# A change to a kernel

A Trainium2 kernel in raw Bass. Each change is traced through the code before it is run; then its result is given, and at the end why.

## The inputs

From the reference program:

~~~python
D_MODEL = 1024
BATCH = 1
SEQ = 512
DEPTH = 1
DEC_BATCH = 8
DEC_SEQ = 4
PAST_LEN = 4096
PAGE_SIZE = 128
MIX_W = D_MODEL
HEAD_DIM = 64
RET_HEADS = (MIX_W // 2) // HEAD_DIM
RET_W = RET_HEADS * HEAD_DIM
MOBA_HEADS = (MIX_W - RET_W) // HEAD_DIM
MOBA_W = MOBA_HEADS * HEAD_DIM
RET_CHUNK = 128
MOBA_BLOCK = 256
MOBA_TOPK = 3
MOBA_Q_CHUNK = 16
D_FF = -(-8 * D_MODEL // (3 * 256)) * 256
ROPE_BASE = 10000.0
NORM_EPS = 1e-6
IN_COLS = 4 * RET_W + 3 * MOBA_W
SPLITS = (RET_W, 2 * RET_W, 3 * RET_W, 4 * RET_W, 4 * RET_W + MOBA_W, 4 * RET_W + 2 * MOBA_W)
kernel_name = 'hybrid_retention_moba_adaln_step'
_drawn_inputs = setup_inputs
def setup_inputs(seed: int = 0) -> dict:
    key = jax.random.key(seed)
    ks = jax.random.split(key, 24)
    f32 = jnp.float32
    n_pages = PAST_LEN // PAGE_SIZE
    n_pool = (DEC_BATCH * n_pages * 5) // 4
    def nrm(k, shape, s):
        return jax.random.normal(k, shape, f32) * s
    page_table = jax.random.permutation(ks[6], n_pool)[:DEC_BATCH * n_pages].reshape(DEC_BATCH, n_pages).astype(jnp.int32)
    return {
        'x_prompt': nrm(ks[0], (BATCH, SEQ, D_MODEL), 1.0),
        'x_sample': nrm(ks[1], (DEC_BATCH, DEC_SEQ, D_MODEL), 1.0),
        'cache_k': nrm(ks[2], (DEPTH, n_pool, PAGE_SIZE, MOBA_HEADS, HEAD_DIM), 1.0),
        'cache_v': nrm(ks[3], (DEPTH, n_pool, PAGE_SIZE, MOBA_HEADS, HEAD_DIM), 1.0),
        'state_ret': nrm(ks[4], (DEPTH, DEC_BATCH, RET_HEADS, HEAD_DIM, HEAD_DIM), 0.3),
        'page_table': page_table,
        'c_prompt': nrm(ks[5], (BATCH, D_MODEL), 1.0),
        'c_sample': nrm(ks[7], (DEC_BATCH, D_MODEL), 1.0),
        'norm1_w': 1.0 + nrm(ks[8], (DEPTH, D_MODEL), 0.05),
        'norm2_w': 1.0 + nrm(ks[9], (DEPTH, D_MODEL), 0.05),
        'final_w': 1.0 + nrm(ks[10], (D_MODEL,), 0.05),
        'w_mod': nrm(ks[11], (DEPTH, D_MODEL, 6 * D_MODEL), 0.5 * D_MODEL ** -0.5),
        'b_mod': nrm(ks[12], (DEPTH, 6 * D_MODEL), 0.01),
        'w_in': nrm(ks[13], (DEPTH, D_MODEL, IN_COLS), D_MODEL ** -0.5),
        'ret_gn_w': 1.0 + nrm(ks[14], (DEPTH, RET_W), 0.05),
        'moba_norm_w': 1.0 + nrm(ks[15], (DEPTH, MOBA_W), 0.05),
        'w_out': nrm(ks[16], (DEPTH, MIX_W, D_MODEL), MIX_W ** -0.5),
        'w_gate': nrm(ks[17], (DEPTH, D_MODEL, D_FF), D_MODEL ** -0.5),
        'w_up': nrm(ks[18], (DEPTH, D_MODEL, D_FF), D_MODEL ** -0.5),
        'w_down': nrm(ks[19], (DEPTH, D_FF, D_MODEL), D_FF ** -0.5),
    }
def setup_inputs(seed=0):
    import zlib
    import numpy as np
    out = dict(_drawn_inputs(seed))
    spreads = {}
    factors = {'norm2_w': 3.696, 'ret_gn_w': 8.0, 'moba_norm_w': 5.166}
    for name, (base, spread) in spreads.items():
        noise = np.random.default_rng([zlib.crc32(name.encode()), seed]).standard_normal(out[name].shape)
        drawn = base * np.exp(spread * noise) if base else spread * noise
        out[name] = jnp.asarray(drawn.astype(out[name].dtype))
    for name, factor in factors.items():
        out[name] = (out[name] * factor).astype(out[name].dtype)
    return out
~~~

## The kernel

This version passes the check below. Parts that the changes do not touch are left out, as marked.

~~~python
from contextlib import ExitStack
import numpy as np
import concourse.bass as bass
from concourse import mybir
F32, F32R, I32 = mybir.dt.float32, mybir.dt.float32r, mybir.dt.int32
ALU, ACT, AX = mybir.AluOpType, mybir.ActivationFunctionType, mybir.AxisListType
P = 128
DM = 1024
T = 512
NB_SEQ, TS = 8, 4
S = NB_SEQ * TS
HD = 64
H = 8
HP = H // 2
W = H * HD
# ... lines 16 to 29 left out
CHUNK = 256
NIN = (4 * W + 3 * W) // CHUNK
NMOD = 6 * DM // CHUNK
RQ, RK, RV, RG, MQ, MK, MV = (W // P * i for i in range(7))
# ... lines 34 to 98 left out
def decoder_step(nc, x_prompt, x_sample, cache_k, cache_v, state_ret, page_table, c_prompt, c_sample,
# ... lines 100 to 104 left out
    def sem(name):
        return persist.enter_context(nc.semaphore(name))
    def allocator(stack):
        return lambda name, shape, dt=F32: stack.enter_context(nc.sbuf_tensor(name, shape, dt))
    sb = allocator(persist)
    ct = sb("ct", [P, NC])
    def C(name):
        at, shape = where[name]
        n = int(np.prod(shape[1:]))
        v = ct[:shape[0], at:at + n]
        return v.rearrange("p (a b) -> p a b", a=shape[1]) if len(shape) == 3 else v
    ident, ones = C("ident"), C("ones")
# ... lines 117 to 121 left out
    stage = [sb(f"stage{i}", [P, T]) for i in range(2)]
# ... lines 123 to 129 left out
    dense = ExitStack()
    tmp = allocator(dense)
    raw = [tmp(f"raw{i}", [P, KT, CHUNK]) for i in range(2)]
    whi = [tmp(f"whi{i}", [P, KT, P], F32R) for i in range(2)]
    wlo = [tmp(f"wlo{i}", [P, KT, P], F32R) for i in range(2)]
# ... lines 135 to 140 stand in the diff
    sb2 = allocator(mid)
    zs = sb2("zs", [S, NIN * CHUNK])
    cT = sb2("cT", [P, KT, 32])
    sm = sb2("sm", [P, 960])
    mst = sb2("mst", [P, P])
    era1 = ExitStack()
    tmp = allocator(era1)
    zT = tmp("zT", [P, 28, T])
    era1a = ExitStack()
    tmp = allocator(era1a)
# ... lines 151 to 155 left out
    era1a.close()
    era1b = ExitStack()
    tmp = allocator(era1b)
    rvtok = tmp("rvtok", [P, TT, W])
    mvtok = tmp("mvtok", [P, TT, W])
    scr = tmp("scr", [P, 7, T])
    sst = tmp("sst", [P, 4, HD])
    era1b.close()
    sq_ret = Kb[2][:, :].rearrange("p (i w) -> p i w", i=TT)
    sq_moba = Kb[3][:, :].rearrange("p (i w) -> p i w", i=TT)
    rettok = zT[:, RV:RV + 4, :]
    mobatok = zT[:, MV:MV + 4, :]
    era1.close()
# ... lines 169 to 177 stand in the diff
    pe_x = tmp("pe_x", [P, NGRP, P])
    pT = tmp("pT", [P, NGRP, P])
    qbb = tmp("qbb", [P, W // 32, S])
    kbb = tmp("kbb", [P, W // 32, S])
# ... lines 182 to 192 stand in the diff
    era2.close()
    mid.close()
    era3 = ExitStack()
    tmp = allocator(era3)
    x2T = tmp("x2T", [P, KT, T])
# ... lines 198 to 200 left out
    tmp = allocator(era3a)
    xP2 = tmp("xP2", [P, TT, DM])
    gmod = tmp("gmod", [S, DM])
    rb = tmp("rb", [P, T])
# ... lines 205 to 207 left out
    tmp = allocator(era3b)
# ... lines 209 to 212 left out
    tmp = allocator(era4)
# ... lines 214 to 218 left out
    bank = [persist.enter_context(nc.psum_tensor(f"bank{i}", [P, 512], F32)) for i in range(8)]
    s_ident = sem("ident_loaded")
    s_const, s_x, s_xs, s_c = sem("const_loaded"), sem("x_loaded"), sem("xs_loaded"), sem("c_loaded")
# ... lines 222 to 227 left out
    s_ss, s_sev = sem("sample_done"), sem("sample_evicted+2")
    s_md, s_mt, s_wm = sem("mod_chunk_done"), sem("gain_ready"), sem("mod_w_loaded")
    s_mev, s_mtp, s_mp = sem("mod_copied+2"), sem("mod_turned+1"), sem("mod_pair_kept+1")
# ... lines 231 to 233 left out
    s_xst, s_hs = sem("xs_turned"), sem("asT_ready")
    s_vt1, s_vt2 = sem("values_turned"), sem("values_copied")
    s_qk, s_sc, s_nm, s_p = sem("moba_qk"), sem("moba_scores"), sem("moba_negmax"), sem("moba_probs+1")
# ... lines 237 to 243 stand in the diff
    s_srot, s_sqt, s_sqe, s_sa = sem("s_rotated"), sem("s_qk_turned"), sem("s_qkT"), sem("s_scores")
# ... lines 245 to 250 stand in the diff
    s_v = [sem(f"v_loaded{i}") for i in range(8)]
    s_kt, s_lg, s_own, s_s1 = sem("k_turned"), sem("logits+2"), sem("own_logits"), sem("block_sums")
    s_gt, s_mx, s_mxt, s_rm = sem("gates"), sem("part_max"), sem("part_max_turned"), sem("row_max")
# ... lines 254 to 293 left out
        step(NB_SEQ, 0, head=False)
    block = persist.enter_context(nc.Block())
    @block.sync
    def _(sp):
        def store(dst, src):
            sp.dma_start(dst, src).then_inc(s_out, 16)
# ... lines 300 to 302 left out
        sp.sem_inc(s_rs, 16)
# ... lines 304 to 315 left out
        sp.dma_start(ct[:, P:], const[:, P:]).then_inc(s_const, 16)
        with sp.Fori(1, NMA // 2) as i:
            for u in range(2):
                sp.wait_ge(s_md, 2 * i + u - 1)
                chunk(u, w_mod_v, bass.ds((2 * i + u) * CHUNK, CHUNK))
        for u in range(2):
            sp.wait_ge(s_md, NMA - 1 + u)
            chunk(u, w_in_v, slice(u * CHUNK, (u + 1) * CHUNK))
        def mod_beside(n):
            sp.dma_start(rawm[:, :, :], w_mod_v[:, :, bass.ds((NMA + n) * CHUNK, CHUNK)]).then_inc(s_wm, 16)
        mod_beside(0)
        with sp.Fori(1, NIN // 2) as i:
            for u in range(2):
                sp.wait_ge(s_ss, 2 * i + u - 1)
                chunk(u, w_in_v, bass.ds((2 * i + u) * CHUNK, CHUNK))
                sp.wait_ge(s_md, NMA + 2 * i + u - 1)
                mod_beside(2 * i + u - 1)
        sp.wait_ge(s_md, NMA + NIN - 1)
        mod_beside(NIN - 1)
        for u in range(2):
            sp.wait_ge(s_ss, NIN - 1 + u)
            chunk(u, w_mod_v, slice((NMA + NIN + u) * CHUNK, (NMA + NIN + u + 1) * CHUNK))
        sp.wait_ge(s_vt2, 4)
        sp.dma_start(k_prompt[0, 0].rearrange("(i p) h d -> p i (h d)", p=P), scr[:, 0:4, :]).then_inc(s_kst, 16)
        sp.wait_ge(s_vt2, 8)
        sp.dma_start(v_prompt[0, 0].rearrange("(i p) h d -> p i (h d)", p=P), mvtok[:, :, :]).then_inc(s_vst, 16)
        sp.wait_ge(s_sev, NIN + 2)
        store(k_sample[0].rearrange("b t h d -> (b t) (h d)"), zs[:, 5 * W:6 * W])
        store(v_sample[0].rearrange("b t h d -> (b t) (h d)"), zs[:, 6 * W:7 * W])
        cv = cache_v[0].rearrange("n p h d -> n p (h d)")
        sp.wait_ge(s_ss, NIN)
        for s in range(8):
            r = sp.value_load(pt[0:1, s:s + 1], min_val=0, max_val=cv.shape[0] - 1)
            sp.dma_start(VB[s][:, :], cv[bass.ds(r, 1), :, :].rearrange("a p c -> (a p) c")).then_inc(s_v[s], 16)
# ... lines 350 to 356 stand in the diff
        with sp.Fori(1, NB_SEQ * NPAGE // 8) as i:
            for s in range(8):
                r = sp.value_load(pt[0:1, bass.ds(i * 8 + s, 1)], min_val=0, max_val=cv.shape[0] - 1)
                sp.wait_ge(s_vd, i * 8 + s - 7)
                sp.dma_start(VB[s][:, :], cv[bass.ds(r, 1), :, :].rearrange("a p c -> (a p) c")).then_inc(s_v[s], 16)
        for u in range(2):
            sp.wait_ge(s_lg, NGRP * NB_SEQ + 2)
            sp.wait_ge(s_md, NMOD - 1 + u)
# ... lines 365 to 399 left out
    def _(pool):
        pool.wait_ge(s_idx, 1)
        pool.wait_ge(s_ss, NIN)
# ... lines 403 to 408 stand in the diff
                pool.tensor_copy(kix[u][:, :], kidx[:, bass.ds(4 * i + u, 1)])
                pool.drain()
                pool.indirect_dma_start(Kb[u][:, :], None, ck, bass.IndirectOffsetOnAxis(kix[u][:, :], 0)).then_inc(s_k[u], 16)
    @block.scalar
    def _(act):
        for s in (s_p, s_pte):
            act.sem_inc(s, 1)
        act.sem_inc(s_le, 2)
        act.sem_inc(s_roc, 1)
        act.sem_inc(s_mev, 2)
        act.wait_ge(s_c, 32)
        act.activation(crow[:, :], crow[:, :], ACT.Silu).then_inc(s_silu, 1)
        def keep_mod(pair, e):
            act.wait_ge(s_md, 2 * pair + e + 1)
            act.wait_ge(s_mtp, pair + 1)
# ... lines 424 to 429 left out
        for i in range(TT):
            act.activation(sq[:, :], xP[:, i, :], ACT.Square, accum_out=st[:, i:i + 1])
            act.drain()
# ... lines 433 to 438 left out
        act.drain()
# ... lines 440 to 446 left out
        def stage_hi(k, n):
            act.wait_ge(s_stg, n + 1)
            act.activation(ahi[:, k, :], stage[k % 2][:, :], ACT.Copy).then_inc(s_hhi, 1)
# ... lines 450 to 461 left out
        def stage_pairs(F, B, pairs, loads, evict):
# ... lines 463 to 471 left out
            if pairs > 1:
                with act.Fori(0, pairs - 1) as i:
                    body(i, False)
            body(pairs - 1, True)
        def evict_z(i, q):
            act.wait_ge(s_ft, 4 * i + q + 3)
            act.activation(zT[:, bass.ds(4 * i + q, 1), :].rearrange("p a t -> p (a t)"), bank[q % 2][:, :], ACT.Copy).then_inc(s_ev, 1)
            if q % 2:
                keep_mod(NMA // 2 + i, q // 2)
# ... lines 481 to 493 stand in the diff
            act.activation(scr[:, 3, :], zT[:, bass.ds(MK + hp, 1), :].rearrange("p a t -> p (a t)"), ACT.Copy)
            act.activation(scr[:, 0, :], zT[:, bass.ds(MQ + hp, 1), :].rearrange("p a t -> p (a t)"), ACT.Copy).then_inc(s_qk, 1)
        def probs(b, u):
            n = (u + 1) * P
            act.wait_ge(s_nm, 4 * b + u + 1)
            act.wait_ge(s_ptp, 4 * b + u + 1)
            act.activation(scr[:, 1, 0:n], bank[5][:, 0:n], ACT.Exp, scale=SCALE,
                           bias=st2[:, 20 + u % 2:21 + u % 2], accum_out=st[:, 16 + u:17 + u]).then_inc(s_p, 1)
        def probs_t(b, u):
            n = (u + 1) * P
            act.wait_ge(s_ptp, 4 * b + u + 2)
            act.wait_ge(s_pv, 4 * b + u + 1)
            act.activation(scr[:, 2, 0:n], bank[6][:, 0:n], ACT.Copy).then_inc(s_pte, 1)
# ... lines 507 to 523 left out
        def step(b, par, head=True, tail=True, rest=True):
# ... lines 525 to 531 left out
                if head and slot in (3, 7):
                    keep_logits(b, slot // 4)
            if head and par == 1:
                act.wait_ge(s_sc, 4 * b + 4)
# ... lines 536 to 542 stand in the diff
        act.wait_ge(s_hn, 1)
        act.activation(sq_ret, rettok, ACT.Square)
        act.wait_ge(s_on, 4 * H + 1)
        act.activation(sq_moba, mobatok, ACT.Square).then_inc(s_hsq, 1)
        act.activation(zT[:, RG:RG + 4, :], zT[:, RG:RG + 4, :], ACT.Silu).then_inc(s_sg, 1)
# ... lines 548 to 561 left out
        for f in range(KT):
# ... lines 563 to 569 left out
            act.activation(stage[f % 2][:, :], x2T[:, f, :], ACT.Square).then_inc(s_sqx, 1)
# ... lines 571 to 578 left out
        act.drain()
# ... lines 580 to 585 left out
        def evict_ffn(i, q):
            act.wait_ge(s_ft, F_FFN + 4 * i + q + 3)
            if q % 2 == 0:
                act.wait_ge(s_fl, 2 * i + q // 2 + 1)
                act.activation(stage[0][:, :], bank[0][:, :], ACT.Silu).then_inc(s_ev, 1)
            else:
                act.wait_ge(s_ev, F_FFN + 4 * i + q + 3)
                act.activation(fhi[:, bass.ds(2 * i + q // 2, 1), :].rearrange("p a t -> p (a t)"), stage[1][:, :], ACT.Copy).then_inc(s_fh, 1)
                act.wait_ge(s_ss, N_FFN + 2 * i + q // 2 + 1)
                act.wait_ge(s_sev, N_FFN + 2 * i + q // 2 + 2)
                act.activation(asm[0:64, 0:64], bank[4 + q // 2][0:64, 0:64], ACT.Silu).then_inc(s_ssl, 1)
# ... lines 597 to 604 left out
        for i in range(TT + 1):
# ... lines 606 to 619 left out
            act.drain().then_inc(s_ysq, 1)
            act.wait_ge(s_yi, i + 1)
            act.activation(st2[0:n, 1:2], st2[0:n, 0:1], ACT.Sqrt).then_inc(s_yr, 1)
    @block.tensor
# ... lines 624 to 630 stand in the diff
        for k in range(KT):
            last = pe.transpose(bank[4][:, k * NSEQ:(k + 1) * NSEQ], crow[:, k * P:(k + 1) * P], ident[0:NSEQ, 0:NSEQ])
        last.then_inc(s_ctp, 1)
        pe.wait_ge(s_vec, 80)
        pe.transpose(bank[5][:, 0:NVEC], vrow[:, :], ident[0:NVEC, 0:NVEC]).then_inc(s_vtp, 1)
        pe.wait_ge(s_ct, 1)
        def mod_chunk(buf, pair, e):
# ... lines 638 to 642 left out
            last.then_inc(s_md, 1)
        def turn_mod(pair):
            pe.wait_ge(s_mp, pair + 1)
            pe.wait_ge(s_mev, 2 * pair + 4)
            pe.transpose(bank[3][:, 0:P], mst[:, :], ident).then_inc(s_mtp, 1)
# ... lines 648 to 653 left out
        pe.wait_ge(s_const, 16)
# ... lines 655 to 686 left out
        def stage_pair(F, N, i, after=None, ready=None, sample_ready=None):
            for q in range(4):
# ... lines 689 to 692 left out
                if q % 2:
                    pe.wait_ge(s_sev, N + 2 * i + q // 2 + 1)
# ... lines 695 to 707 left out
        for u in range(2):
            pe.wait_ge(s_w[u], 16 * (B_MODB + 1))
            mod_chunk(raw[u], NMOD // 2 - 1, u)
        turn_mod(NMOD // 2 - 1)
        pe.wait_ge(s_mp, NMOD // 2 + 1)
        pe.wait_ge(s_ev, 2 * NIN + 2)
        n = 0
        for sec in (MK, MV, RV):
            for j in range(4):
                if n >= 2:
                    pe.wait_ge(s_vt2, n - 1)
                for i in range(TT):
                    last = pe.transpose(bank[2 + n % 2][:, i * P:(i + 1) * P], zT[:, sec + j, i * P:(i + 1) * P], ident)
# ... lines 721 to 745 stand in the diff
            for h2 in range(2):
                r = 64 * h2
                for c in range(TT):
                    last = pe.matmul(bank[6 + h2][:, c * HD:(c + 1) * HD], scr[:, 5 + h2, c * P:(c + 1) * P],
                                     rvtok[:, c, bass.ds(hp * P + r, HD)], start=True, stop=(c == 0))
                    if c:
# ... lines 752 to 762 stand in the diff
            for hp in range(HP):
                last = pe.matmul(bank[4 + h2][0:S, hp * S:(hp + 1) * S], sT[r:r + 64, 1, hp, :], sT[r:r + 64, 0, hp, :],
                                 start=True, stop=True)
        last.then_inc(s_sa, 1)
        pe.wait_ge(s_sad, 1)
        pe.wait_ge(s_roc, 2 * HP + 1)
        pe.wait_ge(s_state, 16)
        for h2 in range(2):
            r = 64 * h2
            for hp in range(HP):
                at = 2 * W + (2 * hp + h2) * HD
                pe.matmul(bank[6 + h2][r:r + 64, hp * S:(hp + 1) * S], zs[:, at:at + HD], ats[:, 2 * hp + h2, :],
                          start=True, stop=False, skip_group_check=True)
                for b in range(NB_SEQ):
                    last = pe.matmul(bank[6 + h2][r:r + 64, hp * S + TS * b:hp * S + TS * (b + 1)],
                                     state[r:r + 64, b, hp, :], sT[r:r + 64, 2, hp, TS * b:TS * (b + 1)],
                                     start=False, stop=(b == NB_SEQ - 1), skip_group_check=True)
        last.then_inc(s_so, 1)
        pe.wait_ge(s_soc, 1)
        for hp in range(HP):
            last = pe.transpose(bank[0][0:S, hp * P:(hp + 1) * P], sT[:, 0, :, :].rearrange("p a b -> p (a b)")[:, hp * S:(hp + 1) * S], ident)
# ... lines 784 to 793 stand in the diff
        for hp in range(HP):
            last = pe.transpose(bank[1][:, hp * S:(hp + 1) * S], ret_s[:, hp * P:(hp + 1) * P], ident[0:S, 0:S])
        last.then_inc(s_srt, 1)
        pe.wait_ge(s_sas, 1)
        def scores(b, pair, par, u):
            r, n = 64 * par, (u + 1) * P
            pe.wait_ge(s_p, 4 * b + u + 1)
            pe.matmul(bank[5][:, 0:n], scr[r:r + 64, 0, n - P:n],
                      scr[r:r + 64, 3, 0:n], start=True, stop=True).then_inc(s_sc, 1)
        def turn(b, u):
# ... lines 804 to 807 left out
            last.then_inc(s_ptp, 1)
        def weigh(b, pair, par, u):
# ... lines 810 to 814 left out
            last.then_inc(s_pv, 1)
# ... lines 816 to 845 left out
        def fold(b):
            pe.wait_ge(s_of, b + 1)
            pe.matmul(bank[3][0:32, 128:128 + HD], C("sum_pv"), sm[:, 832:896], start=True, stop=True).then_inc(s_oe, 1)
        def step(b, par, head=True, tail=True, rest=True):
# ... lines 850 to 854 left out
            for slot in range(8):
# ... lines 856 to 868 left out
                if tail and slot == 2:
                    pe.wait_ge(s_mx, prev + 1)
                    pe.transpose(bank[3][0:1, 0:P], sm[:, 56:57], ident).then_inc(s_mxt, 1)
# ... lines 872 to 882 left out
                if tail and slot == 4:
                    pe.transpose(bank[3][0:S, 0:P], sm[:, 576:608], ident).then_inc(s_tt, 1)
                if tail and slot == 5:
                    pe.wait_ge(s_rsm, prev + 1)
                    pe.wait_ge(s_to, prev + 1)
                    pe.matmul(bank[3][0:32, 0:1], C("sum_g"), sm[:, 650:651], start=True, stop=True).then_inc(s_den, 1)
# ... lines 889 to 933 left out
        def sum_squares(k):
            pe.wait_ge(s_sqx, k + 1)
            pe.matmul(bank[2][:, :], ones, stage[k % 2][:, :], start=(k == 0), stop=(k == KT - 1)).then_inc(s_ssm, 1)
        pe.wait_ge(s_xr, KT)
        for f in range(1, KT):
# ... lines 939 to 942 left out
            if f % 2:
                pe.wait_ge(s_sev, N_OUT + f // 2 + 1)
# ... lines 945 to 951 left out
        def turn_ff(n):
            pe.wait_ge(s_sev, N_FFN + n + 3)
            pe.transpose(bank[7][:, 0:P], asm[:, 64:192], ident).then_inc(s_smt, 1)
# ... lines 955 to 965 left out
        for fb in range(DM // CHUNK):
            for n, kd in enumerate(KD):
                for half in range(2):
                    if n == 0 and fb != 1:
                        pe.wait_ge(s_ev, F_DOWN + half + (2 * fb - 1 if fb else 1))
                    tile(F_DOWN + 2 * c + half, half, kd, fhi, flo, 8 * n, bank[2 * (fb % 2) + half], n == 0, n == 2)
                if n == 0:
                    pe.wait_ge(s_sev, N_DOWN + fb + 1)
# ... lines 974 to 983 left out
    def _(dve):
        tt, ts, cp = dve.tensor_tensor, dve.tensor_scalar, dve.tensor_copy
        for s in (s_ev, s_sev):
            dve.sem_inc(s, 2)
        for s in (s_fl, s_mp, s_on):
            dve.sem_inc(s, 1)
        dve.memset(cT[:, :, :], 0.0)
        dve.drain()
        def then(ins):
            dve.drain()
            return ins
        dve.wait_ge(s_ctp, 1)
        cp(cT[:, :, 0:NSEQ], bank[4][:, 0:KT * NSEQ].rearrange("p (k s) -> p k s", k=KT)).then_inc(s_ct, 1)
# ... lines 997 to 999 left out
        dve.wait_ge(s_const, 16)
# ... lines 1001 to 1009 left out
        dve.drain().then_inc(s_rin, 1)
        def modulation(pair):
            dve.wait_ge(s_mtp, pair + 2)
# ... lines 1013 to 1018 left out
            dve.drain().then_inc(s_mp, 1)
        def gains(f0, v0):
            dve.scalar_tensor_tensor(gain[:, :, :], mT[:, f0:f0 + KT, :], 1.0,
                                     vT[:, v0:v0 + KT].unsqueeze(2).broadcast_to((P, KT, NSEQ)), ALU.add, ALU.mult)
            dve.drain().then_inc(s_mt, 1)
# ... lines 1024 to 1026 left out
        def act_lo(k, n):
            dve.wait_ge(s_hhi, n + 1)
            tt(alo[:, k, :], stage[k % 2][:, :], ahi[:, k, :].bitcast(F32), ALU.subtract).then_inc(s_hlo, 1)
        def split_lo(m, q, kd=KT):
            dve.wait_ge(s_hi, m + 1)
            tt(wlo[q % 2][:, 0:kd, :], raw[q // 2][:, 0:kd, q % 2 * P:(q % 2 + 1) * P],
               whi[q % 2][:, 0:kd, :].bitcast(F32), ALU.subtract).then_inc(s_lo, 1)
# ... lines 1034 to 1039 left out
        def sample_h(n, f_shift):
            dve.wait_ge(s_xst, n)
            then(tt(asT4, bank[7][:, 0:KT * S].rearrange("p (k b t) -> p k b t", k=KT, t=TS), by_seq(gain[:, :, 0:NB_SEQ]), ALU.mult))
            tt(asT4, asT4, by_seq(mT[:, f_shift:f_shift + KT, 0:NB_SEQ]), ALU.add).then_inc(s_hs, 1)
# ... lines 1044 to 1058 left out
        def sample_z(i, u):
# ... lines 1060 to 1062 left out
            last.then_inc(s_sev, 1)
# ... lines 1064 to 1066 left out
        stage_pairs(0, NIN // 2, mod_pair_before, sample_z, peel=True)
        for pair in (NMOD // 2 - 2, NMOD // 2 - 1):
            modulation(pair)
        n = 0
        for dst in (scr, mvtok, rvtok):
            for j in range(4):
                dve.wait_ge(s_vt1, n + 1)
                cp(dst[:, 0:4, j * P:(j + 1) * P], bank[2 + n % 2][:, :].rearrange("p (i f) -> p i f", i=TT)).then_inc(s_vt2, 1)
# ... lines 1075 to 1101 stand in the diff
                for h2 in range(2):
                    r = 64 * h2
                    kv = bank[3][r:r + 64, c * P + r:c * P + r + HD]
                    if c == 0:
                        cp(sst[r:r + 64, 0, :], kv)
                    else:
                        dve.scalar_tensor_tensor(sst[r:r + 64, c, :], sst[r:r + 64, c - 1, :],
                                                 C("c_dec")[r:r + 64, bass.ds(hp, 1)], kv, ALU.mult, ALU.add)
                if c < TT - 1:
# ... lines 1111 to 1135 stand in the diff
        for h2 in range(2):
            last = tt(byh2(ats[:, :, :])[:, h2], bank[4 + h2][0:S, 0:P].rearrange("p (h s) -> p h s", h=HP),
                      byh2(C("decay_s"))[:, h2], ALU.mult)
        last.then_inc(s_sad, 1)
        dve.wait_ge(s_so, 1)
        for h2 in range(2):
# ... lines 1142 to 1171 stand in the diff
        then(tt(k3, r3, r3, ALU.mult))
        then(dve.tensor_reduce(st[0:S, 8:8 + H], k3, AX.X, ALU.add))
        then(ts(st2[0:S, 8:8 + H], st[0:S, 8:8 + H], 1.0 / HD, EPS, ALU.mult, ALU.add))
        dve.reciprocal(st2[0:S, 8:8 + H], st2[0:S, 8:8 + H]).then_inc(s_ssq, 1)
# ... lines 1176 to 1181 stand in the diff
        def negmax(b, u):
            n = (u + 1) * P
            dve.wait_ge(s_sc, 4 * b + u + 1)
            then(tt(bank[5][:, n - P:n], bank[5][:, n - P:n], C("causal"), ALU.add))
            then(dve.tensor_reduce(st2[:, 16 + u % 2:17 + u % 2], bank[5][:, 0:n], AX.X, ALU.max))
            then(ts(st2[:, 20 + u % 2:21 + u % 2], st2[:, 16 + u % 2:17 + u % 2], -SCALE, None, ALU.mult)).then_inc(s_nm, 1)
        def norm(b, pair, par, u):
            dve.wait_ge(s_pv, 4 * b + u + 2)
            then(dve.reciprocal(st2[:, 24 + u % 2:25 + u % 2], st[:, 16 + u:17 + u]))
            then(ts(mobatok[:, u, bass.ds(pair * P + par * HD, HD)], bank[7][:, 0:HD],
# ... lines 1192 to 1196 left out
        def block_diagonal(b, par):
# ... lines 1198 to 1203 left out
            dve.drain().then_inc(s_qd, 1)
        def block_sums(b):
# ... lines 1206 to 1210 left out
            dve.drain().then_inc(s_s1, 1)
# ... lines 1212 to 1229 left out
        def row_max(b):
            dve.wait_ge(s_mxt, b + 1)
            then(dve.tensor_reduce(sm[0:1, 900:932], bank[3][0:1, 0:P].rearrange("p (h g t) -> p h t g", g=4, t=4), AX.X, ALU.max))
            then(cp(sm[0:1, 384:512].rearrange("p (h g t) -> p h g t", g=4, t=4),
                    sm[0:1, 900:932].rearrange("p (h t) -> p h t", t=4).unsqueeze(2).broadcast_to((1, 8, 4, 4)))).then_inc(s_rm, 1)
        def exp_bias(b):
            dve.wait_ge(s_mb, b + 1)
            then(ts(sm[:, 328:329], bank[3][:, 0:1], -SCALE, None, ALU.mult))
            then(ts(sm[:, 320:328], sm[:, 48:56], SCALE, sm[:, 328:329], ALU.mult, ALU.add)).then_inc(s_nb, 1)
        def denominators(b):
            dve.wait_ge(s_ex, 2 * b + 2)
            dve.tensor_reduce(sm[:, 650:651], sm[:, 640:649], AX.X, ALU.add).then_inc(s_rsm, 1)
            dve.wait_ge(s_tt, b + 1)
            cp(by_page(sm[0:S, 704:832]), turned(bank[3][0:S, 0:P])).then_inc(s_to, 1)
        def fold_heads(b):
# ... lines 1245 to 1247 left out
            then(dve.tensor_reduce(sm[:, 832:896], od[:, :, :].rearrange("p h d -> p d h"), AX.X, ALU.add)).then_inc(s_of, 1)
# ... lines 1249 to 1256 left out
        def centre_retention():
            dve.wait_ge(s_roc, 2 * HP + 1)
            then(dve.tensor_reduce(s1, heads(rettok), AX.X, ALU.add))
            then(ts(s1, s1, 1.0 / HD, None, ALU.mult))
            then(tt(heads(rettok), heads(rettok), spread(s1), ALU.subtract)).then_inc(s_hn, 1)
        def step(b, par, head=True, tail=True, rest=True):
# ... lines 1263 to 1265 left out
            for slot in range(8):
# ... lines 1267 to 1290 left out
                    denominators(prev)
                if tail and slot == 5:
                    dve.wait_ge(s_den, prev + 1)
# ... lines 1294 to 1301 stand in the diff
            dve.memset(x[:, :, :], 0.0)
        dve.drain()
        block_diagonal(0, 0)
# ... lines 1305 to 1307 left out
        dve.drain()
        dve.tensor_reduce(s1, heads(sq_ret), AX.X, ALU.add)
        then(dve.tensor_reduce(s2, heads(sq_moba), AX.X, ALU.add))
        both = gain[:, :, 0:8]
        then(ts(both, both, 1.0 / HD, EPS, ALU.mult, ALU.add))
# ... lines 1313 to 1317 left out
        for k in range(KT):
# ... lines 1319 to 1322 left out
            else:
                ts(stage[k % 2][:, :], bank[k % 2][:, :], vT[:, V_MN + k - 4:V_MN + k - 3], None, ALU.mult).then_inc(s_stg, 1)
            act_lo(k, KT + k)
            dve.drain()
# ... lines 1327 to 1330 left out
        dve.drain()
# ... lines 1332 to 1337 left out
        tt(oall[:, :, :], oall[:, :, :], st2[0:32, 0:8].unsqueeze(2).broadcast_to((32, NB_SEQ, HD)), ALU.mult).then_inc(s_ofr, 1)
        dve.wait_ge(s_oft, 1)
        for h2 in range(2):
# ... lines 1341 to 1343 left out
        dve.drain()
        tt(asT[:, 4:8, :], asT[:, 4:8, :], vT[:, V_MN:V_MN + 4].unsqueeze(2).broadcast_to((P, HP, S)), ALU.mult)
        dve.drain().then_inc(s_oas, 1)
        asm4 = asm[:, 0:256].rearrange("p (k b t) -> p k b t", k=KT, t=TS)
        def gates(f0, n, dst):
            cp(asm4, by_seq(mT[:, f0:f0 + KT, 0:NB_SEQ]))
            dve.drain().then_inc(s_hs, 1)
# ... lines 1351 to 1353 left out
            dve.drain()
        gates(16, 0, gmod)
        dve.wait_ge(s_xr, KT)
        def residual(f, gate_col, out):
            g = mT[:, gate_col, NB_SEQ:NSEQ]
            dve.scalar_tensor_tensor(x2T[:, f, :], out[:, :], g, x2T[:, f, :], ALU.mult, ALU.add).then_inc(s_ev, 1)
# ... lines 1360 to 1363 left out
        def sample_rows(n, at, src, g, base):
# ... lines 1365 to 1367 left out
            dve.drain().then_inc(s_sev, 1)
            tt(x2s[:, at:at + CHUNK], base[:, at:at + CHUNK], xtmp[:, 0:256], ALU.add)
            dve.drain()
# ... lines 1371 to 1379 left out
        dve.drain().then_inc(s_x2s, 1)
# ... lines 1381 to 1389 left out
        for k in range(KT):
            tt(stage[k % 2][:, :], x2T[:, k, :], rb[:, :], ALU.mult).then_inc(s_nx, 1)
            if k >= 1:
                act_lo(k - 1, 2 * KT + k - 1)
                dve.drain()
        act_lo(KT - 1, 3 * KT - 1)
        sample_h(2, 24)
        def evict_ffn(i, q):
# ... lines 1398 to 1400 left out
            if q % 2:
                dve.wait_ge(s_ft, F_FFN + 4 * i + q + 3)
                dve.wait_ge(s_ev, F_FFN + 4 * i + q + 2)
                tt(stage[1][:, :], stage[0][:, :], bank[1][:, :], ALU.mult).then_inc(s_ev, 1)
# ... lines 1405 to 1407 left out
                dve.drain().then_inc(s_fl, 1)
        def sample_ffn(i, u):
            n = 2 * i + u
            dve.wait_ge(s_ssl, n + 1)
            tt(asm[0:64, 64:128], asm[0:64, 0:64], bank[4 + u][64:128, 0:64], ALU.mult).then_inc(s_sev, 1)
        def keep_turned(n):
# ... lines 1414 to 1416 left out
            dve.drain().then_inc(s_sme, 1)
# ... lines 1418 to 1420 left out
        def evict_down(fb, half):
            dve.wait_ge(s_ft, F_DOWN + 6 * fb + 4 + half + 3)
# ... lines 1423 to 1436 left out
        for half in range(2):
            evict_down(DM // CHUNK - 1, half)
        sample_down(DM // CHUNK - 1)
        dve.drain().then_inc(s_x3, 1)
        dve.wait_ge(s_fw, 16)
        for i in range(TT + 1):
# ... lines 1443 to 1457 left out
            dve.drain().then_inc(s_y, 1)
# ... lines 1459 to 1480 left out
~~~

## The check

Each version is built for the chip and then run in the instruction-level simulator with its race detector on. The run must end, and the outputs must be finite and agree with the reference within bounds. A version can fail by a data race, a semaphore race, a deadlock, NaN or inf, wrong values, a read of memory that it has not written, or a refusal by the build. The simulator fills memory that was never written with NaN and refuses most reads of bytes that still belong to an earlier tile.

## Change 1, to the kernel above

~~~diff
--- before.py
+++ after.py
@@ -135,6 +135,13 @@
     ahi = tmp("ahi", [P, KT, T], F32R)
     alo = tmp("alo", [P, KT, T], F32R)
     dense.close()
+    tmp = allocator(dense)
+    qrs, krs = tmp("qrs", [S, W]), tmp("krs", [S, W])
+    kmask = [tmp(f"kmask{i}", [S, W]) for i in range(2)]
+    ret_s = tmp("ret_s", [S, W])
+    sT = tmp("sT", [P, 3, HP, S])
+    ats = tmp("ats", [S, H, S])
+    dense.close()
     KTb = [sb(f"KT{i}", [P, ROWS, W // 32, 32]) for i in range(2)]
     VB = [sb(f"V{i}", [P, W]) for i in range(8)]
     Kb = [sb(f"K{i}", [P, ROWS * W]) for i in range(4)]
@@ -169,9 +176,6 @@
     era2 = ExitStack()
     tmp = allocator(era2)
     state = tmp("state", [P, NB_SEQ, HP, HD])
-    qrs, krs = tmp("qrs", [S, W]), tmp("krs", [S, W])
-    sT = tmp("sT", [P, 3, HP, S])
-    ats = tmp("ats", [S, H, S])
     era2.close()
     tmp = allocator(era2)
     lgs = tmp("lgs", [P, NGRP, P])
@@ -182,11 +186,6 @@
     era2.close()
     tmp = allocator(era2)
     below_values = tmp("below_values", [P, 28, T])
-    kmask = [tmp(f"kmask{i}", [S, W]) for i in range(2)]
-    ret_s = tmp("ret_s", [S, W])
-    era2.close()
-    tmp = allocator(era2)
-    below_values = tmp("below_values2", [P, 28, T])
     qbd = [tmp(f"qbd{i}", [P, W // 32, 32]) for i in range(2)]
     od = tmp("od", [P, H, HD])
     oall = tmp("oall", [32, NB_SEQ, HD])
@@ -237,7 +236,7 @@
     s_ptp, s_pte, s_pv, s_on = sem("moba_turned+1"), sem("moba_probsT+1"), sem("moba_out+1"), sem("moba_normed+1")
     s_rr, s_rk, s_kt1, s_kt2 = sem("ret_rotated"), sem("ret_k"), sem("ret_kT"), sem("ret_ktok")
     s_ra, s_rad, s_kv, s_st = sem("ret_scores"), sem("ret_decayed"), sem("ret_kv"), sem("ret_state")
-    s_ro, s_roc = sem("ret_out"), sem("ret_copied+1")
+    s_ro, s_roc = sem("ret_out+1"), sem("ret_copied+1")
     s_rs, s_hsq, s_hri, s_hrs = sem("ret_state_stored+16"), sem("head_squares"), sem("head_inverse"), sem("head_rstd")
     s_hn, s_sg = sem("heads_normed"), sem("gate_silu")
     s_kst, s_vst, s_sst = sem("k_prompt_stored"), sem("v_prompt_stored"), sem("ret_sample_stored")
@@ -245,6 +244,7 @@
     s_sad, s_so, s_soc, s_sot = sem("s_decayed"), sem("s_out"), sem("s_out_copied"), sem("s_out_turned")
     s_ssq, s_srs, s_srn, s_srt = sem("s_squares"), sem("s_rstd"), sem("s_normed"), sem("s_norm_turned")
     s_sas, s_ssg = sem("s_ret_mixed"), sem("s_gate_silu")
+    s_sdc = sem("s_state_decayed")
     s_km, s_kvs, s_sts = sem("s_kmask"), sem("s_kv"), sem("s_state_new")
     s_idx, s_qd = sem("page_rows"), sem("qbd_ready")
     s_k = [sem(f"k_loaded{i}") for i in range(4)]
@@ -350,7 +350,7 @@
         with sp.Fori(0, HP) as hp:
             sp.wait_ge(s_st, hp + 1)
             sp.dma_start(ret_prompt[0, 0].rearrange("h d v -> (h d) v")[bass.ds(hp * P, P), :], sst[:, 3, :]).then_inc(s_rs, 16)
-        sp.wait_ge(s_ro, HP)
+        sp.wait_ge(s_rk, 2 * HP)
         sp.dma_start(state[:, :, :, :], state_ret[0].rearrange("b (hp h2) d v -> (h2 d) b hp v", h2=2)).then_inc(s_state, 16)
         sp.wait_ge(s_sts, NB_SEQ)
         sp.dma_start(ret_sample[0].rearrange("b (hp h2) d v -> (h2 d) b hp v", h2=2), state[:, :, :, :]).then_inc(s_sst, 16)
@@ -403,6 +403,35 @@
         ck = cache_k[0].rearrange("n (a r) h d -> (n a) (r h d)", r=ROWS)
         for u in range(4):
             pool.indirect_dma_start(Kb[u][:, :], None, ck, bass.IndirectOffsetOnAxis(kidx[:, u:u + 1], 0)).then_inc(s_k[u], 16)
+        pool.wait_ge(s_sev, NIN + 2)
+        pool.wait_ge(s_md, NMOD)
+        pool.wait_ge(s_const, 16)
+        cos = C("cos_s").unsqueeze(1).broadcast_to((S, H, 32))
+        sin = C("sin_s").unsqueeze(1).broadcast_to((S, H, 32))
+        ta = kmask[0][:, 0:256].rearrange("p (h d) -> p h d", h=H)
+        tb = kmask[1][:, 0:256].rearrange("p (h d) -> p h d", h=H)
+        for n, dst in enumerate((qrs, krs)):
+            z = zs[:, n * W:(n + 1) * W].rearrange("p (h c d) -> p h c d", h=H, c=2)
+            o = dst[:, :].rearrange("p (h c d) -> p h c d", h=H, c=2)
+            for half, op in enumerate((ALU.subtract, ALU.add)):
+                pool.tensor_tensor(ta, z[:, :, half, :], cos, ALU.mult)
+                pool.tensor_tensor(tb, z[:, :, 1 - half, :], sin, ALU.mult)
+                pool.drain()
+                pool.tensor_tensor(o[:, :, half, :], ta, tb, op)
+                pool.drain()
+        pool.sem_inc(s_srot, 1)
+        def masked_k(b):
+            if b >= 2:
+                pool.wait_ge(s_kvs, b - 1)
+            pool.tensor_tensor(kmask[b % 2][:, :].rearrange("p (h d) -> p h d", h=H), krs[:, :].rearrange("p (h d) -> p h d", h=H),
+                               C("k_dec_s")[:, b, :].unsqueeze(2).broadcast_to((S, H, HD)), ALU.mult).then_inc(s_km, 1)
+        masked_k(0)
+        masked_k(1)
+        pool.wait_ge(s_so, 1)
+        pool.tensor_tensor(state[:, :, :, :], state[:, :, :, :],
+                           C("c_dec_s").unsqueeze(1).unsqueeze(3).broadcast_to((P, NB_SEQ, HP, HD)), ALU.mult).then_inc(s_sdc, 1)
+        for b in range(2, NB_SEQ):
+            masked_k(b)
         with pool.Fori(1, NB_SEQ * NGRP // 4) as i:
             for u in range(4):
                 pool.wait_ge(s_kt, 4 * i + u - 3)
@@ -481,13 +510,13 @@
         stage_pairs(0, B_IN, NIN // 2, lambda i: 16 * (B_IN + i + 1), evict_z)
         for e in range(2):
             keep_mod(NMOD // 2 - 1, e)
+        act.wait_ge(s_sev, NIN + 2)
+        act.activation(zs[:, 3 * W:4 * W], zs[:, 3 * W:4 * W], ACT.Silu).then_inc(s_ssg, 1)
         with act.Fori(0, HP) as hp:
-            act.wait_ge(s_ro, hp + 1)
+            act.wait_ge(s_ro, hp + 2)
             for h2 in range(2):
                 act.activation(rettok[:, :, bass.ds(hp * P + h2 * HD, HD)],
                                bank[6 + h2][:, 0:4 * HD].rearrange("p (c v) -> p c v", c=4), ACT.Copy).then_inc(s_roc, 1)
-        act.wait_ge(s_srot, 1)
-        act.activation(zs[:, 3 * W:4 * W], zs[:, 3 * W:4 * W], ACT.Silu).then_inc(s_ssg, 1)
         act.wait_ge(s_ssq, 1)
         act.activation(st2[0:S, 0:H], st2[0:S, 8:8 + H], ACT.Sqrt).then_inc(s_srs, 1)
         def copy_qk(hp):
@@ -536,7 +565,7 @@
                 if isinstance(b, int) and b == NB_SEQ - 1:
                     return
                 copy_qk(b // 2 + 1 if isinstance(b, int) else (b - 1) // 2 + 1)
-        act.wait_ge(s_ro, HP)
+        act.wait_ge(s_ro, HP + 1)
         act.wait_ge(s_sst, 16)
         copy_qk(0)
         moba_steps(act, step)
@@ -624,7 +653,7 @@
     def _(pe):
         for s in (s_ft, s_lg):
             pe.sem_inc(s, 2)
-        for s in (s_ptp, s_pv, s_mtp):
+        for s in (s_ptp, s_pv, s_mtp, s_ro):
             pe.sem_inc(s, 1)
         pe.wait_ge(s_ident, 16)
         pe.wait_ge(s_silu, 1)
@@ -721,25 +750,35 @@
                 last.then_inc(s_vt1, 1)
                 n += 1
         pe.wait_ge(s_vt2, 12)
-        with pe.Fori(0, HP) as hp:
-            for n, sec in enumerate((RQ, RK)):
+        def rotate(hp):
+            for n, sec in enumerate((RK, RQ)):
                 pe.matmul(bank[n][:, :], C("rot"), zT[:, bass.ds(sec + hp, 1), :].rearrange("p a t -> p (a t)"),
                           start=True, stop=True).then_inc(s_rr, 1)
-            pe.wait_ge(s_rk, hp + 1)
+        def retention(hp, last_pair):
+            pe.wait_ge(s_rk, 2 * hp + 1)
             for c in range(TT):
                 last = pe.transpose(bank[2][:, c * P:(c + 1) * P], scr[:, 1, c * P:(c + 1) * P], ident)
             last.then_inc(s_kt1, 1)
+            pe.wait_ge(s_rk, 2 * hp + 2)
             for h2 in range(2):
                 r = 64 * h2
                 for c in range(TT):
                     last = pe.matmul(bank[4 + h2][:, c * P:(c + 1) * P], scr[r:r + 64, 1, c * P:(c + 1) * P],
                                      scr[r:r + 64, 0, c * P:(c + 1) * P], start=True, stop=True)
             last.then_inc(s_ra, 1)
+            if not last_pair:
+                rotate(hp + 1)
             pe.wait_ge(s_kt2, hp + 1)
             for c in range(TT):
                 last = pe.matmul(bank[3][:, c * P:(c + 1) * P], scr[:, 4, c * P:(c + 1) * P],
                                  rvtok[:, c, bass.ds(hp * P, P)], start=True, stop=True)
             last.then_inc(s_kv, 1)
+            if last_pair:
+                pe.wait_ge(s_srot, 1)
+                for n, x in enumerate((qrs, krs)):
+                    for j in range(HP):
+                        last = pe.transpose(bank[2][:, (n * HP + j) * S:(n * HP + j + 1) * S], x[:, j * P:(j + 1) * P], ident[0:S, 0:S])
+                last.then_inc(s_sqt, 1)
             pe.wait_ge(s_rad, hp + 1)
             pe.wait_ge(s_st, hp + 1)
             pe.wait_ge(s_roc, 2 * hp + 1)
@@ -752,11 +791,10 @@
                         last = pe.matmul(bank[6 + h2][:, c * HD:(c + 1) * HD], scr[r:r + 64, 2, c * P:(c + 1) * P],
                                          sst[r:r + 64, c - 1, :], start=False, stop=True)
             last.then_inc(s_ro, 1)
-        pe.wait_ge(s_srot, 1)
-        for n, x in enumerate((qrs, krs)):
-            for hp in range(HP):
-                last = pe.transpose(bank[0][:, (n * HP + hp) * S:(n * HP + hp + 1) * S], x[:, hp * P:(hp + 1) * P], ident[0:S, 0:S])
-        last.then_inc(s_sqt, 1)
+        rotate(0)
+        with pe.Fori(0, HP - 1) as hp:
+            retention(hp, False)
+        retention(HP - 1, True)
         pe.wait_ge(s_sqe, 1)
         for h2 in range(2):
             r = 64 * h2
@@ -784,10 +822,10 @@
         last.then_inc(s_sot, 1)
         for b in range(NB_SEQ):
             pe.wait_ge(s_km, b + 1)
-            if b >= 2:
-                pe.wait_ge(s_sts, b - 1)
+            if b >= 4:
+                pe.wait_ge(s_sts, b - 3)
             for hp in range(HP):
-                last = pe.matmul(bank[2 + b % 2][:, hp * P:(hp + 1) * P], kmask[b % 2][:, hp * P:(hp + 1) * P],
+                last = pe.matmul(bank[2 + b % 4][:, hp * P:(hp + 1) * P], kmask[b % 2][:, hp * P:(hp + 1) * P],
                                  zs[:, 2 * W + hp * P:2 * W + (hp + 1) * P], start=True, stop=True)
             last.then_inc(s_kvs, 1)
         pe.wait_ge(s_srn, 1)
@@ -1075,27 +1113,23 @@
                 n += 1
         dec3 = C("decay")
         dve.wait_ge(s_kst, 16)
-        with dve.Fori(0, HP) as hp:
-            for n, sec in enumerate((RQ, RK)):
+        def retention(hp, last_pair):
+            for n, sec in enumerate((RK, RQ)):
                 dve.wait_ge(s_rr, 2 * hp + n + 1)
                 tt(scr[:, 3, :], zT[:, bass.ds(sec + hp, 1), :].rearrange("p a t -> p (a t)"), C("cos"), ALU.mult)
                 then(tt(stage[0][:, :], bank[n][:, :], C("sin"), ALU.mult))
-                then(tt(scr[:, n, :], scr[:, 3, :], stage[0][:, :], ALU.add))
-                if n == 0:
-                    then(tt(scr[:, 2, :].rearrange("p (c i) -> p c i", c=4), scr[:, 0, :].rearrange("p (c i) -> p c i", c=4),
-                            C("q_dec")[:, bass.ds(hp, 1), :].broadcast_to((P, 4, P)), ALU.mult))
-                if n == 0:
-                    dve.drain()
-                else:
-                    dve.drain().then_inc(s_rk, 1)
+                then(tt(scr[:, 1 - n, :], scr[:, 3, :], stage[0][:, :], ALU.add))
+                dve.drain().then_inc(s_rk, 1)
             dve.wait_ge(s_kt1, hp + 1)
             tt(scr[:, 4, :].rearrange("p (c h d) -> p c h d", c=4, h=2), bank[2][:, :].rearrange("p (c h d) -> p c h d", c=4, h=2),
                C("k_dec")[:, bass.ds(2 * hp, 2)].unsqueeze(1).unsqueeze(3).broadcast_to((P, 4, 2, HD)), ALU.mult).then_inc(s_kt2, 1)
             dve.wait_ge(s_ra, hp + 1)
+            dve.wait_ge(s_ro, hp + 1)
             for h2 in range(2):
-                last = tt(scr[:, 5 + h2, :].rearrange("p (c i) -> p c i", c=4), bank[4 + h2][:, :].rearrange("p (c i) -> p c i", c=4),
-                          dec3[:, bass.ds(2 * hp + h2, 1), :].broadcast_to((P, 4, P)), ALU.mult)
-            last.then_inc(s_rad, 1)
+                tt(scr[:, 5 + h2, :].rearrange("p (c i) -> p c i", c=4), bank[4 + h2][:, :].rearrange("p (c i) -> p c i", c=4),
+                   dec3[:, bass.ds(2 * hp + h2, 1), :].broadcast_to((P, 4, P)), ALU.mult)
+            tt(scr[:, 2, :].rearrange("p (c i) -> p c i", c=4), scr[:, 0, :].rearrange("p (c i) -> p c i", c=4),
+               C("q_dec")[:, bass.ds(hp, 1), :].broadcast_to((P, 4, P)), ALU.mult).then_inc(s_rad, 1)
             dve.wait_ge(s_kv, hp + 1)
             dve.wait_ge(s_rs, 16 * hp + 16)
             for c in range(TT):
@@ -1111,25 +1145,12 @@
                     dve.drain()
                 else:
                     dve.drain().then_inc(s_st, 1)
-            dve.wait_ge(s_ro, hp + 1)
-        dve.wait_ge(s_rs, 16 * HP + 16)
-        cos = C("cos_s").unsqueeze(1).broadcast_to((S, H, 32))
-        sin = C("sin_s").unsqueeze(1).broadcast_to((S, H, 32))
-        ta = kmask[0][:, 0:256].rearrange("p (h d) -> p h d", h=H)
-        tb = kmask[1][:, 0:256].rearrange("p (h d) -> p h d", h=H)
-        for n, dst in enumerate((qrs, krs)):
-            z = zs[:, n * W:(n + 1) * W].rearrange("p (h c d) -> p h c d", h=H, c=2)
-            o = dst[:, :].rearrange("p (h c d) -> p h c d", h=H, c=2)
-            tt(ta, z[:, :, 0, :], cos, ALU.mult)
-            then(tt(tb, z[:, :, 1, :], sin, ALU.mult))
-            then(tt(o[:, :, 0, :], ta, tb, ALU.subtract))
-            tt(ta, z[:, :, 1, :], cos, ALU.mult)
-            then(tt(tb, z[:, :, 0, :], sin, ALU.mult))
-            then(tt(o[:, :, 1, :], ta, tb, ALU.add))
-        dve.drain().then_inc(s_srot, 1)
+        with dve.Fori(0, HP - 1) as hp:
+            retention(hp, False)
+        retention(HP - 1, True)
         dve.wait_ge(s_sqt, 1)
-        cp(sT[:, 0, :, :], bank[0][:, 0:P].rearrange("p (h s) -> p h s", h=HP))
-        then(cp(sT[:, 1, :, :], bank[0][:, P:2 * P].rearrange("p (h s) -> p h s", h=HP)))
+        cp(sT[:, 0, :, :], bank[2][:, 0:P].rearrange("p (h s) -> p h s", h=HP))
+        then(cp(sT[:, 1, :, :], bank[2][:, P:2 * P].rearrange("p (h s) -> p h s", h=HP)))
         tt(sT[:, 2, :, :], sT[:, 0, :, :], C("q_dec_s"), ALU.mult).then_inc(s_sqe, 1)
         dve.wait_ge(s_sa, 1)
         byh2 = lambda x: x.rearrange("p (hp h2) s -> p h2 hp s", h2=2)
@@ -1142,30 +1163,11 @@
             r = 64 * h2
             last = cp(sT[r:r + 64, 0, :, :], bank[6 + h2][r:r + 64, 0:P].rearrange("p (h s) -> p h s", h=HP))
         last.then_inc(s_soc, 1)
-        cd = C("c_dec_s").unsqueeze(1).unsqueeze(3).broadcast_to((P, NB_SEQ, HP, HD))
-        then(tt(state[:, :, :, :], state[:, :, :, :], cd, ALU.mult))
-        def masked_k(b):
-            if b >= 2:
-                dve.wait_ge(s_kvs, b - 1)
-            tt(kmask[b % 2][:, :].rearrange("p (h d) -> p h d", h=H), krs[:, :].rearrange("p (h d) -> p h d", h=H),
-               C("k_dec_s")[:, b, :].unsqueeze(2).broadcast_to((S, H, HD)), ALU.mult).then_inc(s_km, 1)
-        masked_k(0)
-        for b in range(NB_SEQ):
-            if b < NB_SEQ - 1:
-                masked_k(b + 1)
-            dve.wait_ge(s_kvs, b + 1)
-            for h2 in range(2):
-                r = 64 * h2
-                last = tt(state[r:r + 64, b, :, :], state[r:r + 64, b, :, :],
-                          bank[2 + b % 2][r:r + 64, :].rearrange("p (h c) -> p h c", h=HP)[:, :, r:r + HD], ALU.add)
-            last.then_inc(s_sts, 1)
         dve.wait_ge(s_sot, 1)
         dve.wait_ge(s_ssg, 1)
         r3 = ret_s[:, :].rearrange("p (h d) -> p h d", h=H)
-        k3 = kmask[0][:, :].rearrange("p (h d) -> p h d", h=H)
+        k3 = qrs[:, :].rearrange("p (h d) -> p h d", h=H)
         sp3 = lambda x: x.unsqueeze(2).broadcast_to((S, H, HD))
-        dve.drain()
-        dve.wait_ge(s_kvs, NB_SEQ)
         then(dve.tensor_reduce(st[0:S, 0:H], bank[0][0:S, :].rearrange("p (h d) -> p h d", h=H), AX.X, ALU.add))
         then(ts(st[0:S, 0:H], st[0:S, 0:H], 1.0 / HD, None, ALU.mult))
         then(tt(r3, bank[0][0:S, :].rearrange("p (h d) -> p h d", h=H), sp3(st[0:S, 0:H]), ALU.subtract))
@@ -1176,6 +1178,14 @@
         dve.wait_ge(s_srs, 1)
         then(tt(r3, r3, sp3(st2[0:S, 0:H]), ALU.mult))
         tt(ret_s[:, :], ret_s[:, :], zs[:, 3 * W:4 * W], ALU.mult).then_inc(s_srn, 1)
+        dve.wait_ge(s_sdc, 1)
+        for b in range(NB_SEQ):
+            dve.wait_ge(s_kvs, b + 1)
+            for h2 in range(2):
+                r = 64 * h2
+                last = tt(state[r:r + 64, b, :, :], state[r:r + 64, b, :, :],
+                          bank[2 + b % 4][r:r + 64, :].rearrange("p (h c) -> p h c", h=HP)[:, :, r:r + HD], ALU.add)
+            last.then_inc(s_sts, 1)
         dve.wait_ge(s_srt, 1)
         tt(asT[:, 0:4, :], bank[1][:, 0:P].rearrange("p (h s) -> p h s", h=HP),
            vT[:, V_GN:V_GN + 4].unsqueeze(2).broadcast_to((P, HP, S)), ALU.mult).then_inc(s_sas, 1)
@@ -1294,8 +1304,6 @@
                     then(dve.reciprocal(sm[0:32, 941 - par:942 - par], bank[3][0:32, 0:1])).then_inc(s_rcp, 1)
                 if rest and slot == 6:
                     keep_out(b - 2, par)
-        dve.wait_ge(s_sas, 1)
-        dve.wait_ge(s_sst, 16)
         dve.transpose(qbb[0:32, :, :], zs[:, 4 * W:5 * W])
         dve.transpose(kbb[0:32, :, :], zs[:, 5 * W:6 * W])
         for x in qbd:
~~~

### Trace

1. Hunks in order.
- Allocation: qrs, krs, kmask, ret_s, sT, ats move from era2 into a reopened `dense`, under KTb; qbd, od, oall keep their offset.
- Semaphores: s_ro starts at 1; s_sdc is new.
- sp: the state load waits `s_rk, 2 * HP`.
- pool: sample rotation, masked_k and state decay arrive.
- act: the zs Silu moves up; s_ro waits shift by one.
- pe: rotate is pipelined, K first; sample q/k turn into bank 2 inside the last pair; the kv loop uses banks 2 to 5.
- dve: retention is reordered, sample rotation and decay leave, state adds come after s_srn.
- dve tail: waits on s_sas and s_sst are removed before the qbb transposes.

2. Dense overlay. raw0 and raw1 are 8*256*4 = 8192 bytes each. The new tiles are five of 2048, sT 1536 and ats 1024: 12800 bytes, inside raw0+raw1. KTb takes 2*8192 there later (ROWS is 4, since sq_ret views Kb as 4*512). Is raw still being read when pool writes kmask[0]? `pool.wait_ge(s_md, NMOD)` means all 24 chunks, 8+14+2, are multiplied, the last two from raw[0] and raw[1]. Earlier users were cleared before those loads. Pool's first writes are ordered.

3. Can KTb be filled while these tiles are read? KTb is filled by DVE, after DVE's instruction that raises `s_sas`. DVE raises s_sas after s_srt and after all state adds, so PE reads of kmask and ret_s, and pool's reads of krs, are behind it. That order holds.

4. Pool rotation. zs columns 0 to 1023 are covered by `s_sev, NIN + 2`, constants by s_const. ta and tb are drained before the combining operation, which is drained before they are rewritten. All operands are SBUF, on the same 32 partitions. Signs: half 0 is z0*cos - z1*sin, half 1 is z1*cos + z0*sin, as in the removed code.

5. `pool.sem_inc(s_srot, 1)` is a separate instruction after `pool.drain()`. Could it fire early? The Trainium skill warns that an increment on a trailing sequencer instruction is no completion signal and that the increment belongs on the drain, which waits for idle. Here a drain stands between the last write and the increment. Whether that drain holds the sequencer is not stated there. The printed `pool.drain()` before the indirect DMA that reads kix relies on the same holding. This is left as a residual risk, not a finding.

6. Retention, hp=0. rotate(0) fills bank 0 (K) and bank 1 (Q). DVE writes scr[1], s_rk=1, then scr[0], s_rk=2. PE turns at 1 and scores at 2, matching `2 * hp + 1` and `+ 2`. rotate(1) refills banks 0 and 1 after s_rk 2, so DVE has read both.
DVE waits s_ra 1, so PE's reads of scr[0] and scr[1] are over before the next trip writes them. It waits `s_ro, hp + 1` = 1, met by the seed; at hp=1 it needs 2, the first output done, before scr[2], scr[5], scr[6] and sst change. ACT's `hp + 2` matches.
At hp=3, s_rk reaches 8 and s_ro 5 = HP+1. scr[4] is protected by s_kv, bank 2 by s_kt2, bank 3 by s_st, banks 4 and 5 by s_rad, banks 6 and 7 by s_roc. s_rad sits on the third of three DVE operations; that queue is FIFO and the old increment likewise sat on the last of its group.

7. Last pair: PE writes bank 2 with the sample turns after `s_kt2, hp + 1`, so DVE has finished with bank 2. DVE copies after s_sqt, into sT; PE resumes on s_sqe. Pool's s_srot depends on s_sev, s_md and s_const, all raised before retention: no cycle.

8. State load. state is 8*4*64*4 = 8192 bytes at era2's base, exactly zT rows 0 to 3, the RQ rows. s_rk=8 means every RQ row has been multiplied by PE and read by DVE. rettok, at row 8, is clear.

9. Decay. Pool waits s_so, after every state read by PE; PE itself waited s_state. DVE adds after s_sdc. masked_k(2) waits s_kvs 1, masked_k(7) waits 6, so the alternate kmask slot is free. PE at b=4 reuses bank 2 after s_sts 1; at b=7 bank 5 after s_sts 4. For b=0 to 3, banks 2 to 5 were last read before s_sqe, s_st and s_sad, all waited. DVE raises s_srn before its adds, using ACT's s_srs, so PE's later `s_srn` wait is no cycle. k3 on qrs comes after s_sqt, its last reader.

10. Removed tail waits. Eight slots per step and ROWS 4 against 32 pages give NGRP 8: lgs fills 0 to 4096, pe_x to 8192, pT to 12288, qbb starts at 12288. Thus the qbb and kbb writes fall on dead RK rows, above state, whose store may be in flight. qbd, od and oall lie at 57344 to 65536, on rvtok, whose PE reads ended before s_so, which DVE waited. lgs starts after ACT's retained `s_sst, 16`.

11. Removed `s_rs, 16 * HP + 16`. It was the printed wait on the last sst store. sst sits at 88064 in era1, beyond qbd, od and oall, so era2 never reuses it. Do era3 or era4 tiles? Offset from mid is 19712+88064 = 107776. Their full layouts and later store waits are left out, so an overlap cannot be established.

12. Silu on zs columns 3W to 4W after `s_sev, NIN + 2`: the gate is written, and its reader waits s_ssg.

13. No printed line gives a fault. The riskiest new access is pool writing over raw, closed by `pool.wait_ge(s_md, NMOD)`; the open doubts are the last sst store and the bare s_srot increment. The forecast is a pass, with a data race as the likeliest alternative.

Verdict before the run: it passes the check (chance of passing: 71 in 100).

### Result

The version passed the check.

## Why change 1 passed

A near version deadlocked:

~~~text
DeadlockException: Deadlock detected!
simulate(): machine quiescent with 12 timeline(s) still parked — deadlock:
  Core 0: DVE waits for PE, PE waits for DVE.
  The program has branches, so an instruction said to be still to come may never run.
  Core 0: DVE is stuck at I-8745 (FusedRegOps, just before kernel.py:1129): ret_out (Sem159) is 0 and must be >= 1. PE I-2559 (Matmult, kernel.py:791) would add 1, but comes 18 instructions after I-2521, where PE is stuck; 1 more instruction would add to it.
[cut]
~~~

From that version to this one:

~~~diff
--- before.py
+++ after.py
@@ -237,5 +237,5 @@
     s_rr, s_rk, s_kt1, s_kt2 = sem("ret_rotated"), sem("ret_k"), sem("ret_kT"), sem("ret_ktok")
     s_ra, s_rad, s_kv, s_st = sem("ret_scores"), sem("ret_decayed"), sem("ret_kv"), sem("ret_state")
-    s_ro, s_roc = sem("ret_out"), sem("ret_copied+1")
+    s_ro, s_roc = sem("ret_out+1"), sem("ret_copied+1")
     s_rs, s_hsq, s_hri, s_hrs = sem("ret_state_stored+16"), sem("head_squares"), sem("head_inverse"), sem("head_rstd")
     s_hn, s_sg = sem("heads_normed"), sem("gate_silu")
@@ -514,5 +514,5 @@
         act.activation(zs[:, 3 * W:4 * W], zs[:, 3 * W:4 * W], ACT.Silu).then_inc(s_ssg, 1)
         with act.Fori(0, HP) as hp:
-            act.wait_ge(s_ro, hp + 1)
+            act.wait_ge(s_ro, hp + 2)
             for h2 in range(2):
                 act.activation(rettok[:, :, bass.ds(hp * P + h2 * HD, HD)],
@@ -566,5 +566,5 @@
                     return
                 copy_qk(b // 2 + 1 if isinstance(b, int) else (b - 1) // 2 + 1)
-        act.wait_ge(s_ro, HP)
+        act.wait_ge(s_ro, HP + 1)
         act.wait_ge(s_sst, 16)
         copy_qk(0)
@@ -654,5 +654,5 @@
         for s in (s_ft, s_lg):
             pe.sem_inc(s, 2)
-        for s in (s_ptp, s_pv, s_mtp):
+        for s in (s_ptp, s_pv, s_mtp, s_ro):
             pe.sem_inc(s, 1)
         pe.wait_ge(s_ident, 16)
~~~

The easiest place to break is the wait DVE gains in `retention`: `dve.wait_ge(s_ro, hp + 1)`, placed before the writes to `scr[:, 5 + h2, :]` and `scr[:, 2, :]`. Those writes raise s_rad, and PE waits `s_rad, hp + 1` before the output matmuls that raise s_ro. On trip 0 DVE would therefore need an output that cannot start until DVE has gone on. The seed opens this ring: s_ro is added to PE's tuple ahead of `pe.sem_inc(s, 1)`, so trip 0 finds 1. Trip 1 needs 2, the first real output, which is the intended protection of the scr slots and sst.

The near version has the same DVE wait but no seed. Its message says ret_out is 0 and must be >= 1, and that PE's I-2559 would add 1 but lies 18 instructions beyond I-2521, where PE is stuck. The message does not print that wait; it is likely `pe.wait_ge(s_rad, hp + 1)`.

The seed moves every other consumer by one: ACT's copy waits `hp + 2`, and its later wait is `HP + 1`. With the seed alone, ACT's copy could pass before the first output existed (not run). The deciding rule comes from code and message: a semaphore wait is met only by increments that can be reached without it.

The trace in hindsight. The forecast was right. Step 6 decided it: it found that trip 0's `s_ro, hp + 1` is "met by the seed" and followed ACT's `hp + 2` and the final 5 = HP+1. For the simulator's check the result settles step 11's doubt about the last sst store and step 5's bare s_srot increment; it settles neither for the chip. Step 11 rested on left-out era3 and era4 lines, and step 10's NGRP 8 was inferred from slots and pages rather than printed.

To carry over. When a cross-engine wait for the previous trip's completion moves ahead of the work that enables this trip's completion and keeps its count (here `hp + 1`), check that the semaphore starts one higher and that every other wait on it moves by one.
